# Transformer block: pooling with self-attention, cross-attention, SwiGLU feed-forward on 256 tokens

A Trainium2 kernel in Tile, and a series of changes to it. Each change is traced through the code, then its result is given.

Weights stream through `Stream`: a load fills a "raw" tile, which is split into a high and a low F32R part, and `three` adds high-high, high-low and low-high matmuls in PSUM. Several projections use a seven-product block scheme on sums and differences of quarters; the weight sums are built in DRAM tiles such as `sum_z` and `gs_z` by accumulating loads from `nc.gpsimd`. Normalised rows `h2` are transposed into `h2T` (split parts) and `h2f` (plain F32), and `make_forms` turns `h2f` into the row combinations `extra` that `Rows` uses for the two chunks named in `ROWS`. Most large activations share eleven slots of tag "a8" in pool `ap`. Slots, cross-engine waits and DRAM hazards are derived from tile accesses, and `tc.manual_schedule()` is entered before the work is issued.

## The inputs

The reference program's inputs, by name, type and shape:

~~~text
x: float32 [1, 256, 1024]
mem: float32 [1, 256, 1024]
w_in: float32 [1, 1024, 2048]
w_pool: float32 [1, 4, 128, 128]
pool_scale: float32 [1, 512]
w_out: float32 [1, 1024, 1024]
ln1_g: float32 [1, 1024]
ln1_b: float32 [1, 1024]
w_xq: float32 [1, 1024, 1024]
w_xkv: float32 [1, 1024, 2048]
w_xo: float32 [1, 1024, 1024]
ln2_g: float32 [1, 1024]
ln2_b: float32 [1, 1024]
w_gate: float32 [1, 1024, 2816]
w_up: float32 [1, 1024, 2816]
w_down: float32 [1, 2816, 1024]
ln3_g: float32 [1, 1024]
ln3_b: float32 [1, 1024]
~~~

## The kernel

This version passes the check below. Parts that the changes do not touch are left out, as marked.

~~~python
from contextlib import ExitStack
import concourse.bass as bass
import concourse.tile as tile
from concourse import mybir
from concourse.masks import make_identity
from concourse._compat import with_exitstack
F32 = mybir.dt.float32
F32R = mybir.dt.float32r
AF = mybir.ActivationFunctionType
OP = mybir.AluOpType
AX = mybir.AxisListType
P = 128
D = 1024
S = 256
T = S // P
KD = D // P
CW = 256
HD = 64
XH = 4
DFF = 2816
FB = DFF // P
NFC = DFF // CW
WINDOWS = (2, 4, 8, 16)
PADW = 16
ALPHA = 2.0 ** 0.25
EPS = 1e-5
NEG = -3.0e38
RAW_BUFS, W_BUFS, LATE_BUFS = 7, 8, 1
A8_BUFS = 11
PR_BUFS = 6
BUSY = 7
MIXED = (2, 0)
CROSSED = (0, 1)
SINGLE = (2, 3, 6, 7)
DOWN = (1, 2, 3, 4, 5, 6, 7, 8, 10, 0, 9)
SUMMED = DOWN[:-2]
LAST = DOWN[-2:]
ROWS = (5, 6)
ALL = slice(None)
CUT = 640
def r32(t):
    return t.bitcast(F32)
class Stream:
    def __init__(self, nc, raw_pool, pool):
        self.nc, self.raw_pool, self.pool = nc, raw_pool, pool
        self.fourth, self.held_raw = {}, {}
        self.src, self.raws, self.tiles, self.homes = [], [], [], []
# ... lines 48 to 50 left out
        self.cuts, self.casts = {}, {}
        self.homes_of, self.slots = {"ring": pool}, [[-1, "ring"] for _ in range(W_BUFS)]
        self.ahead, self.unsplit, self.apart = W_BUFS, [], False
    def add(self, src, parts=2):
        n = src.shape[1] // parts
        first = len(self.src)
        self.src += [src[:, i * n:(i + 1) * n, :] for i in range(parts)]
        return range(first, len(self.src))
    def add_fourth(self, src, of):
        number = len(self.src)
        self.src.append(src)
        self.fourth[number] = of
        self.held_raw[of] = number
        return number
    def before(self, number, load):
        self.loads.setdefault(number, []).append(load)
    def before_split(self, number, split):
        self.splits.setdefault(number, []).append(split)
    def fetch(self, upto, queue):
        while len(self.raws) < min(upto, len(self.src)):
# ... lines 71 to 76 left out
            else:
                raw = self.raw_pool.tile(self.shape(i), F32, tag="raw", name=f"w{i}r")
# ... lines 79 to 84 left out
    def shape(self, i):
        if i in self.fourth:
            i = self.fourth[i]
        return list(self.src[i].shape)
    def widen(self, kind, pool):
        self.homes_of[kind] = pool
        self.slots.append([-1, kind])
        self.ahead += 1
    def fetch_ahead(self):
        while len(self.raws) < len(self.src):
# ... lines 95 to 97 left out
            if len(waiting) >= RAW_BUFS:
                break
            self.fetch(i + 1, self.nc.sync)
    def narrow(self, kind):
        self.slots = [slot for slot in self.slots if slot[1] != kind]
        self.ahead -= 1
    def whole(self):
        return self.unsplit[0][0] if self.unsplit else len(self.tiles)
    def cast(self):
# ... lines 107 to 114 left out
        if kind in ("last", "acts"):
            _, n, width = shape = self.shape(i)
            both = self.homes_of[kind].tile([P, 2 * n, width], F32R, name=f"w{i}b", tag="a8")
            hi, lo = both[:, :n], both[:, n:]
        else:
            hi, lo = (self.homes_of[kind].tile(self.shape(i), F32R, name=f"w{i}{part}", **tag)
# ... lines 121 to 133 left out
    def low(self):
        if self.unsplit:
            i, hi, lo, s = self.unsplit.pop(0)
            self.nc.vector.tensor_sub(lo[:, :, s], self.raws[i][:, :, s], r32(hi[:, :, s]))
            self.fetch_ahead()
    def prepare(self, upto):
        while len(self.tiles) < min(upto, len(self.src)):
            self.cast()
        while self.whole() < min(upto, len(self.src)):
            self.low()
    def more(self, n=1):
        for _ in range(n):
            if len(self.tiles) < min(self.used + self.ahead, len(self.src)):
                self.cast()
    def next(self):
        if not self.held:
            self.prepare(min(self.used + self.ahead, len(self.tiles) + 1))
# ... lines 151 to 157 left out
    def parts_of(self, numbers, k):
        n = self.src[numbers[0]].shape[1]
        hi, lo = self.tiles[numbers[k // n]]
        return hi[:, k % n, :], lo[:, k % n, :]
    def rows(self, numbers):
        return sum(self.src[i].shape[1] for i in numbers)
    def done(self, numbers, k):
        n = self.src[numbers[0]].shape[1]
        if k % n == n - 1:
            self.used += 1
# ... lines 168 to 171 left out
):
    nc = tc.nc
    cp = ctx.enter_context(tc.tile_pool(name="const", bufs=1))
    dram = ctx.enter_context(tc.tile_pool(name="dram", bufs=1, space=bass.MemoryType.DRAM))
    rp = ctx.enter_context(tc.tile_pool(name="raw", bufs=RAW_BUFS, side="right"))
    wp = ctx.enter_context(tc.tile_pool(name="weights", bufs=W_BUFS))
    ap = ctx.enter_context(tc.tile_pool(name="acts", bufs=A8_BUFS))
    sp = ctx.enter_context(tc.tile_pool(name="small", bufs=3))
    pa = ctx.enter_context(tc.tile_pool(name="pacc", bufs=4, space=bass.MemoryType.PSUM))
    pb = ctx.enter_context(tc.tile_pool(name="pmisc", bufs=4, space=bass.MemoryType.PSUM))
    ctx.enter_context(tc.manual_schedule())
    early = ctx.enter_context(ExitStack())
    ep = early.enter_context(tc.tile_pool(name="early", bufs=1))
    def a8(name, dt=F32):
        return ap.tile([P, KD, S], dt, tag="a8", name=name)
    def bank(name):
        return pb.tile([P, 512], F32, tag="b", name=name)
    def accbank(name):
        return pa.tile([P, 512], F32, tag="acc", name=name)
    ws = Stream(nc, rp, wp)
    def cols(w, c):
        return ws.add(w[c])
    def rows(w, k0, c0, nk=1, width=D):
        return ws.add(w[k0 * P:(k0 + nk) * P, c0:c0 + width].rearrange("(k p) n -> p k n", p=P), 1)
    def block(w, at, shape):
        j, n = shape
        return w[at:at + P * j * n].rearrange("(p j n) -> p j n", p=P, j=j)
# ... lines 199 to 210 left out
    mix_z = dram.tile([P, 2, len(MIXED), 512], F32, name="mix_z")
    mix_w = dram.tile([P, len(MIXED), 512], F32, name="mix_w")
# ... lines 213 to 222 left out
    xo_z = dram.tile([P, 2, len(CROSSED), 512], F32, name="xo_z")
    xo_w = dram.tile([P, len(CROSSED), 512], F32, name="xo_w")
# ... lines 225 to 234 left out
    gs_z = dram.tile([P, 2, KD // 2, 512], F32, name="gs_z")
    gs_w = dram.tile([P, KD // 2, 512], F32, name="gs_w")
# ... lines 237 to 247 left out
    sum_z = dram.tile([P, 2, len(SUMMED), 512], F32, name="sum_z")
    sum_w = dram.tile([P, len(SUMMED), 512], F32, name="sum_w")
# ... lines 250 to 261 left out
    xt = ap.tile([P, T, D], F32, tag="a8", name="xt")
    class Both:
        def __init__(self, name):
            self.tiles = [ap.tile([P, KD // 2, 2, S], F32R, tag="a8", name=f"{name}{i}") for i in range(2)]
        def parts(self, k, n, ts=ALL):
            t, j = self.tiles[k // 4], k % 4
            return t[:, j:j + n, 0, ts], t[:, j:j + n, 1, ts]
        def pair(self, k, ts=ALL):
            t, j = self.tiles[k // 4], k % 4
            return t[:, j, 0, ts], t[:, j, 1, ts]
        def both(self, k):
            return self.tiles[k // 4][:, k % 4].rearrange("p a s -> p (a s)")
    xT, mT = Both("xT"), Both("mT")
    def load_x():
        for t in range(T):
            nc.sync.dma_start(xt[:, t, :], x[t * P:(t + 1) * P, :])
    xr = a8("xr")
    home = [ap.tile([P, 4, 512], F32, tag="a8", name=f"wr{i}") for i in range(2)]
    ws.homes = [home[0][:, n:n + 1, :] for n in range(4)]
    ws.homes += [home[1][:, 0:1, :], home[1][:, 1:2, :], home[1][:, 2:4, :]]
    def load_xt(k, n=2):
        nc.sync.dma_start(xr[:, k:k + n, :], block(x_t, k * P * S, (n, S)))
    def split_xt(k, n=2):
        split(*xT.parts(k, n), xr[:, k:k + n, :])
    mr = []
    def load_mem():
        mr.append(a8("mr"))
        nc.sync.dma_start(mr[0], mem_t)
    def split_mem(k):
        split(*mT.parts(k, 4), mr[0][:, k:k + 4, :])
    pool_w = ep.tile([P, 4 * P + 4], F32, name="pool_w")
    psc = pool_w[:, 4 * P:]
    def load_pool():
        nc.sync.dma_start(pool_w, w_pool)
    gb, gbs = {}, {}
    def load_norm(tag, i, v):
        def load():
            if i not in gbs:
                gbs[i] = ap.tile([P, 2, D], F32, tag="a8", name=f"gb{i}")
            gb[tag, i] = gbs[i][:, "gb".index(tag), :]
            nc.sync.dma_start(gb[tag, i], v[None, :].to_broadcast([P, D]))
        return load
    ws.before(c_v[3][0], load_mem)
    for i in c_gu[1][:1]:
        ws.cuts[i] = [(slice(0, 256), nc.sync), (slice(256, 512), nc.sync)]
    ws.before(c_xk[1][0], load_pool)
    ws.before(c_mix[0]["y"], load_x)
    def begin_mix():
        nc.sync.dma_start(mix_z, w_mix[:, 1:3])
        nc.sync.dma_start(mix_w, w_mix[:, 1])
    def load_first():
        gbs[1] = ap.tile([P, 2, D], F32, tag="a8", name="gb1")
        nc.sync.dma_start(gbs[1], ln1[None, :, :].to_broadcast([P, 2, D]))
        gb["g", 1], gb["b", 1] = (gbs[1][:, i, :] for i in range(2))
    ws.before(c_xk[1][1], begin_mix)
    def begin_cross():
        nc.sync.dma_start(xo_z, w_xs[:, 1:3])
        nc.sync.dma_start(xo_w, w_xs[:, 1])
    turned = cp.tile([P, 2, KD], F32, name="turned")
    ws.before(c_xq[1][0], lambda: nc.sync.dma_start(turned, ln2_t))
    ws.before(c_one[0][0], load_first)
    ws.before(c_one[1][0], begin_cross)
    ws.before(c_xone[0][0], lambda: nc.sync.dma_start(gs_z, w_gs[:, 1:3]))
    ws.before(c_xone[2][0], lambda: nc.sync.dma_start(gs_w, w_gs[:, 1]))
    ws.before(c_xq[2][0], load_norm("g", 2, ln2_g))
    ws.before(c_xo[0]["y"], load_norm("b", 2, ln2_b))
    ws.before(c_dn[5]["y"], load_norm("g", 3, ln3_g))
    ws.before(c_dn[5]["w"], load_norm("b", 3, ln3_b))
    THIRD = len(SUMMED) // 3
    def begin_sums(i):
        js = slice(i * THIRD, (i + 1) * THIRD)
        nc.sync.dma_start(sum_z[:, :, js], w_sum[:, 1:3, js])
    def begin_second(i):
        js = slice(i * THIRD, (i + 1) * THIRD)
        nc.sync.dma_start(sum_w[:, js], w_sum[:, 1, js])
    for i, c in enumerate((1, 2, 8)):
        ws.before(c_gu[c][0], lambda i=i: begin_sums(i))
        ws.before(c_gu[c][2], lambda i=i: begin_second(i))
    def add_to(dst, src):
        nc.gpsimd.dma_start(dst, src, accum_op=OP.add, max_dma_last_dim=8192)
    def add_quarters(i):
        js = slice(i * THIRD, (i + 1) * THIRD)
        add_to(sum_z[:, :, js], w_sum[:, 2:4, js])
        add_to(sum_w[:, js], sum_z[:, 1, js])
    ident = cp.tile([P, P], F32, name="ident")
    nc.vector.memset(ident, 0.0)
    make_identity(nc, ident, nomemset=True)
    ident_r = cp.tile([P, P], F32R, name="ident_r")
    nc.vector.tensor_copy(ident_r, ident)
    tri = ep.tile([P, S], F32, name="tri")
    nc.vector.memset(tri, 0.0)
    nc.gpsimd.affine_select(
        out=tri[:, P:], in_=tri[:, P:], compare_op=OP.is_ge, fill=NEG, base=0,
        pattern=[[-1, P]], channel_multiplier=1,
    )
    cnt = ep.tile([P, PADW], F32, name="cnt")
    nc.gpsimd.iota(cnt, pattern=[[1, PADW]], base=1, channel_multiplier=0,
                   allow_small_or_imprecise_dtypes=True)
    mhalf = cp.tile([P, 96], F32, name="mhalf")[:, 0:1]
    nc.vector.memset(mhalf, -0.5)
    upad = ep.tile([P, 4, PADW + S], F32, name="upad")
    nc.vector.memset(upad[:, :, :PADW], 0.0)
    fac = ep.tile([P, 4, PADW], F32, name="fac")
    def three(ps, w, y, start, stop, part=False):
        (wa, wb), (ya, yb) = w, y
        nc.tensor.matmul(ps, wa, ya, start=start, stop=False, skip_group_check=part)
        nc.tensor.matmul(ps, wa, yb, start=False, stop=False, skip_group_check=part)
        nc.tensor.matmul(ps, wb, ya, start=False, stop=stop, skip_group_check=part)
    def pair(hl, *ix):
        return hl[0][ix], hl[1][ix]
    def proj_both(pss, numbers, yT, group=KD):
        for k0 in range(0, KD, group):
            for k in range(k0, k0 + group):
                hi, _ = ws.get(numbers, k)
                for b, ps in enumerate(pss):
                    nc.tensor.matmul(ps, hi[:, b * P:(b + 1) * P], yT.both(k), start=k == 0, stop=False,
                                     skip_group_check=True)
                yield
            for k in range(k0, k0 + group):
                _, lo = ws.parts_of(numbers, k)
                for b, ps in enumerate(pss):
                    nc.tensor.matmul(ps[:, S:], lo[:, b * P:(b + 1) * P], yT.pair(k)[0], start=False,
                                     stop=k == KD - 1, skip_group_check=True)
                ws.done(numbers, k)
                if ws.pace == 1:
                    ws.next()
                yield
    def proj_n(pss, numbers, yT, last=True):
        for k in range(KD):
            for t, ps in pss.items():
                three(ps, yT.pair(k, slice(t * P, (t + 1) * P)), ws.get(numbers, k), k == 0, k == KD - 1)
            if last:
                ws.done(numbers, k)
            yield
    def proj_rows(acc, chunks, get, pieces, first, last, free, again=False):
        last_k = sum(ws.rows(numbers) for numbers in chunks) - 1
        k0 = 0
        for numbers in chunks:
            nk = ws.rows(numbers)
            for t in sorted({piece[0] for piece in pieces}):
                for j in range(nk):
                    k = k0 + j
                    y = pair(get(k), ALL, slice(t * P, (t + 1) * P))
                    hi, lo = ws.get(numbers, j)
                    for piece in pieces:
                        if piece[0] == t:
                            s = slice(*piece[1:])
                            three(acc[piece], y, (hi[:, s], lo[:, s]), first and k == 0, last and k == last_k,
                                  again)
                    if free and t == pieces[-1][0]:
                        ws.done(numbers, j)
                    yield
            k0 += nk
    def run(gen, n=None):
        while n is None or n > 0:
            if next(gen, gen) is gen:
                return False
            n = None if n is None else n - 1
        return True
    def split(h, l, ps):
        nc.scalar.copy(h, ps)
        nc.vector.tensor_sub(l, ps, r32(h))
    def split_scaled(h, l, ps, scale):
        nc.scalar.mul(h, ps, scale)
        nc.vector.scalar_tensor_tensor(l, ps, scale, r32(h), op0=OP.mult, op1=OP.subtract)
    def transpose_tok(dst, tok, t, k0, copy=None):
        ps = bank("tp")
        for k in range(4):
            nc.tensor.transpose(ps[:, k * P:(k + 1) * P], tok[:, (k0 + k) * P:(k0 + k + 1) * P], ident)
        ts = slice(t * P, (t + 1) * P)
        y = ps.rearrange("p (k t) -> p k t", k=4)
        split(*dst.parts(k0, 4, ts), y)
        if copy is not None:
            nc.scalar.copy(copy[:, k0:k0 + 4, ts], y)
    def transpose_unit(dst, tok, t, k0, y):
        ps = bank("tp")
        for k in range(4):
            nc.tensor.transpose(ps[:, k * P:(k + 1) * P], tok[:, (k0 + k) * P:(k0 + k + 1) * P], ident)
        y = y[:, k0:k0 + 4, t * P:(t + 1) * P]
        for k in range(4):
            nc.scalar.activation(y[:, k, :], ps[:, k * P:(k + 1) * P], AF.Identity,
                                 bias=turned[:, 1, k0 + k:k0 + k + 1], scale=turned[:, 0, k0 + k:k0 + k + 1])
        hi, lo = dst.parts(k0, 4, slice(t * P, (t + 1) * P))
        nc.scalar.copy(hi, y)
        yield
        nc.vector.tensor_sub(lo, y, r32(hi))
    qkT = a8("qkT")
    qT, kT = qkT[:, 0:4, :], qkT[:, 4:8, :]
    def keep_busy(n):
        ps = bank("busy")
        spark = nc.const_aps.tensor(0.0, [P, P], F32)
        for _ in range(n):
            nc.tensor.matmul(ps[:, :P], spark, spark, start=True, stop=True)
    qk = [(accbank if i < 4 else bank)(f"pqk{i}") for i in range(8)]
    def keep_qk(i):
# ... lines 457 to 460 left out
        else:
            nc.scalar.copy(dst, ps[:, S:])
            nc.vector.tensor_add(dst, ps[:, :S], dst)
    def product_qk(k):
        x_hi, x_lo = xT.pair(k)
        first, last = k == 0, k == KD - 1
        def part(i):
            hl = ws.parts_of(c_qk[k], i // 4)
            return [w[:, i % 4 * P:(i % 4 + 1) * P] for w in hl]
        def high(i):
            nc.tensor.matmul(qk[i], part(i)[0], xT.both(k), start=first, stop=False, skip_group_check=True)
        def low(i):
            nc.tensor.matmul(qk[i][:, S:], part(i)[1], x_hi, start=False, stop=last, skip_group_check=True)
        def apart(two):
            for y, at in ((x_hi, slice(0, S)), (x_lo, slice(S, 2 * S))):
                for i in two:
                    nc.tensor.matmul(qk[i][:, at], part(i)[0], y, start=y is x_hi, stop=False, skip_group_check=True)
# ... lines 478 to 526 left out
    def exps(dst, src, mx, sign=1.0):
        sm = sp.tile([P, 2], F32, name="sm", bufs=6)
# ... lines 529 to 531 left out
        return sm
    def scaled(dst, sm):
        nc.vector.reciprocal(sm, sm)
        for j in range(2):
            nc.vector.tensor_scalar(dst[:, j, :], dst[:, j, :], sm[:, j:j + 1], None, op0=OP.mult)
    def negmax(src):
        mx = sp.tile([P, 2], F32, name="mx", bufs=6)
        nc.vector.tensor_reduce(mx, src, op=OP.max, axis=AX.X, negate=True)
        return mx
    probs = {}
    def scores(hq, t):
# ... lines 543 to 551 left out
        for j in range(2):
            pr = sp.tile([P, 2, S], F32, name="pr", bufs=PR_BUFS)[:, :, :w]
            mx = sp.tile([P, 2], F32, name="mx", bufs=6)
# ... lines 555 to 561 left out
    cT = ap.tile([P, 2, 4, S], F32R, tag="a8", name="cT")
    forms = ap.tile([P, len(MIXED), 8, P], F32, tag="a8", name="forms")
    pts, mixed = {}, {}
    def home_of(k):
        if k in SINGLE:
            return cT[:, 0, SINGLE.index(k), :], cT[:, 1, SINGLE.index(k), :]
        i, f = MIXED.index(k // 2), 2 * (k % 2)
        return forms[:, i, f:f + 2, :].rearrange("p t s -> p (t s)"), None
    def add_forms(q, eng=nc.vector):
        eng.tensor_sub(q[..., 4:6, :], q[..., 0:2, :], q[..., 1:4:2, :])
        eng.tensor_sub(q[..., 6, :], q[..., 5, :], q[..., 0, :])
        eng.tensor_add(q[..., 7, :], q[..., 2, :], q[..., 6, :])
    def mix_forms(i):
        t = ap.tile([P, 2, 8, P], F32R, tag="a8", name=f"mix{i}")
        mixed[i] = t[:, 0], t[:, 1]
        split(*mixed[i], forms[:, i])
    def probs_t(hp):
# ... lines 579 to 585 left out
        sb = sp.tile([P, 2, 512], F32, name="sb", tag="pair", bufs=3)
# ... lines 587 to 590 left out
    vt = sp.tile([P, T, 512], F32, name="vt", tag="pair", bufs=3)
# ... lines 592 to 605 left out
    def windows(c):
        cur, n = upad[:, 2 * c:2 * c + 2, :], 1
        for j, g in enumerate((2 * c, 2 * c + 1)):
            while n < WINDOWS[g]:
                nxt = ep.tile([P, 2, PADW + S], F32, name="win", bufs=4)
# ... lines 611 to 614 left out
    def pool_diff(g):
        pl = upad[:, g, PADW:]
        nc.vector.scalar_tensor_tensor(pl, sums[g][:, PADW:], 1.0 / WINDOWS[g], pl, op0=OP.mult, op1=OP.subtract)
# ... lines 618 to 650 left out
    def do_xk():
        for c in range(4):
            pss = [accbank("pxk") for _ in range(2)]
            yield from proj_both(pss, c_xk[c], mT, KD if c else 4)
            left = sp.tile([P, 2, S], F32, name="xkl", tag="pr", bufs=PR_BUFS)
# ... lines 656 to 703 left out
    late = ctx.enter_context(tc.tile_pool(name="late", bufs=LATE_BUFS))
    rows_of = {}
    class Norm:
        def __init__(self, i, t, tok, dst=None):
            self.i, self.tok = i, tok
            if i not in rows_of:
                rows_of[i] = ap.tile([P, T, D], F32, tag="a8", name=f"r{i}")
            self.r = rows_of[i][:, t, :]
            self.dst = self.r if dst is None else dst
            self.st = sp.tile([P, 4, 6], F32, name="st")
            self.n = 0
        def add(self, c0, c1, acc):
            self.sum(c0, c1, acc)
            self.measure(c0, c1)
        def sum(self, c0, c1, acc):
            s = slice(c0, c1)
            nc.vector.scalar_tensor_tensor(self.r[:, s], self.tok[:, s], ALPHA, acc, op0=OP.mult, op1=OP.add)
# ... lines 721 to 726 left out
        def stats(self):
            self.mv = sp.tile([P, 2], F32, name="mv")
            nc.vector.bn_aggr(self.mv, self.st[:, :self.n, :])
            self.rs = sp.tile([P, 1], F32, name="rs")
            nc.gpsimd.tensor_tensor(self.rs, self.mv[:, 1:2], mhalf, op=OP.pow)
        def centre(self, c0, c1, src=None):
            s = slice(c0, c1)
            r = self.r[:, s]
            nc.vector.scalar_tensor_tensor(r, r if src is None else src, self.mv[:, 0:1], gb["g", self.i][:, s],
                                           op0=OP.subtract, op1=OP.mult)
        def scale(self, c0, c1):
            s = slice(c0, c1)
            nc.vector.scalar_tensor_tensor(self.dst[:, s], self.r[:, s], self.rs, gb["b", self.i][:, s],
                                           op0=OP.mult, op1=OP.add)
        def scale_rows(self, c0, c1):
            s = slice(c0, c1)
            nc.scalar.activation(self.dst[:, s], self.r[:, s], AF.Copy, bias=0.0, scale=self.rs)
        def add_bias(self, c0, c1):
            s = slice(c0, c1)
            nc.gpsimd.tensor_add(self.dst[:, s], self.dst[:, s], gb["b", self.i][:, s])
        def unit(self):
            for c0, c1 in HALVES:
                s = slice(c0, c1)
                nc.vector.tensor_scalar(self.r[:, s], self.r[:, s], self.mv[:, 0:1], self.rs,
                                        op0=OP.subtract, op1=OP.mult)
        def vectors(self):
            for c0, c1 in HALVES:
                s = slice(c0, c1)
                nc.vector.tensor_mul(self.r[:, s], self.r[:, s], gb["g", self.i][:, s])
                yield
                nc.vector.tensor_add(self.r[:, s], self.r[:, s], gb["b", self.i][:, s])
                yield
# ... lines 759 to 764 left out
    HALVES = ((0, 512), (512, D))
    PIECES = tuple((t, *half) for t in range(T) for half in HALVES)
    def until(gen):
        for got in gen:
            if got is not None:
                return got
    h1 = ap.tile([P, T, D], F32, tag="a8", name="h1")
    PLAN = {"y": ((0, 2, 2), (1, 3, 7)), "z": ((1, 5, 5), (0, 7, 4)), "w": ((0, 4, 3), (1, 6, 6))}
    mm = {n: accbank(f"m{n}") for n in (2, 3, 1, 6)}
    mm |= {n: bank(f"m{n}") for n in (5, 7, 4, 0)}
    def seven(m, numbers, forms, ahead=True):
        for what, j in (("y", 0), ("z", 0), ("y", 1), ("z", 1), ("o", 0), ("w", 0), ("w", 1)):
            for half, of, n, form in ([(0, 0, 1, 0), (1, 1, 1, 0)] if what == "o" else
# ... lines 778 to 788 left out
    class Shared:
        def __init__(self, norms, m):
            self.norms, self.m = norms, m
            self.sums = [sp.tile([P, 512], F32, name=name, tag="pr", bufs=PR_BUFS) for name in ("m1", "u2", "u3")]
        def residual(self, t, half, y):
            norm, s = self.norms[t], slice(*half)
            nc.vector.scalar_tensor_tensor(norm.r[:, s], norm.tok[:, s], ALPHA, y, op0=OP.mult, op1=OP.add)
        def combine(self, *rows):
            for _ in self.parts(*rows):
                pass
        def parts(self, *rows):
            m, (m1, u2, u3) = self.m, self.sums
            lower, upper = HALVES
# ... lines 802 to 816 left out
    def add(norm, c0, c1, acc):
        nc.vector.tensor_add(norm.r[:, c0:c1], acc, norm.r[:, c0:c1])
    def ones(m, numbers, get, ahead=True):
        if ahead:
            ws.prepare(ws.used + ws.ahead)
# ... lines 822 to 850 left out
    xv = [ap.tile([P, T, D], F32R, tag="a8", name=f"xv{i}") for i in range(2)]
# ... lines 852 to 867 left out
    def do_xq(h):
        pss = [(bank if h == 0 else accbank)("pxq") for _ in range(2)]
        yield from proj_both(pss, c_xq[h], h1T)
        xqT[h] = hi, lo = [sp.tile([P, 2, S], F32R, name=f"xq{i}", tag="pr", bufs=PR_BUFS) for i in range(2)]
        left = sp.tile([P, 2, S], F32, name="xql", tag="pr", bufs=PR_BUFS)
        for f, ps in enumerate(pss):
            nc.scalar.mul(hi[:, f], ps[:, :S], 256 ** -0.5)
            nc.vector.scalar_tensor_tensor(left[:, f], ps[:, :S], 256 ** -0.5, r32(hi[:, f]),
                                           op0=OP.mult, op1=OP.subtract)
            nc.vector.scalar_tensor_tensor(lo[:, f], ps[:, S:], 256 ** -0.5, left[:, f],
                                           op0=OP.mult, op1=OP.add)
    def xscores(h, home=None):
# ... lines 880 to 882 left out
        order += [(t, kk, q_lo, xkT[0]) for t in range(T) for kk in range(2)]
        for n, (t, kk, q, k) in enumerate(order):
            nc.tensor.matmul(ps[:, t, :], q[:, kk, t * P:(t + 1) * P], k[:, 2 * h + kk], start=n == 0,
                             stop=q is q_lo and kk == 1, skip_group_check=True)
        pr = sp.tile([P, 2, S], F32, name="xpr", tag="pr", bufs=PR_BUFS)
        xpr[h] = pr, exps(pr, ps, negmax(ps))
    def xscaled(h):
        pr, sm = xpr[h]
        scaled(pr, sm)
        xpr[h] = pr
    def xprobs_t(h, home=None):
        pp = (home or bank("xpt")).rearrange("p (s t) -> p s t", s=2)
# ... lines 895 to 897 left out
        st = sp.tile([P, 2, 2, S], F32R, name="xst", tag="pair", bufs=3)
        xpt[h] = st[:, 0], st[:, 1]
        split(*xpt[h], pp)
    def xattend(h, home=None):
# ... lines 902 to 906 left out
        if h in CROSSED:
            q = sp.tile([P, 8, P], F32, name="xforms", tag="pair", bufs=3)
            nc.scalar.copy(q[:, 0:4].rearrange("p (d t) s -> p d (t s)", d=2), po)
            add_forms(q)
            t = ap.tile([P, 2, 8, P], F32R, tag="a8", name=f"cross{h}")
# ... lines 912 to 914 left out
        if not others:
            others.append(ap.tile([P, 2, 4, S], F32R, tag="a8", name="others"))
        j = 2 * (h - len(CROSSED))
        split(others[0][:, 0, j:j + 2, :], others[0][:, 1, j:j + 2, :], po)
    ws.widen("late", late)
    ws.widen("last", late)
    ws.widen("acts", ap)
    ws.widen("acts", ap)
    xq = [do_xq(h) for h in range(XH)]
    run(xq[0], 3)
    ws.held = True
    run(xq[0])
    add_to(gs_z, w_gs[:, 2:4])
    ws.apart = True
    def more(n=1):
        for _ in range(n):
            ws.more()
            ws.low()
    more()
    run(xq[1], 7)
    ws.more()
    xscores(0)
# ... lines 937 to 939 left out
    run(xq[1])
    add_to(gs_w, gs_z[:, 1])
    run(xq[2], 3)
    xprobs_t(0)
# ... lines 944 to 966 left out
    def products(j, what, at):
        number = c_xo[j][what]
        ws.prepare(number + 1)
        hi, lo = ws.tiles[number]
        for half, n, form in at:
            three(xm[n], pair(crossed[j], ALL, form), (hi[:, half], lo[:, half]), j == 0, True, True)
    def other(k):
        return others[0][:, 0, k], others[0][:, 1, k]
    def first_rows(k, *pieces):
        return proj_rows({p: xm[2 + PIECES.index(p)] for p in pieces}, [c_xone[k]], lambda _: other(k), pieces,
                         False, True, False, True)
    h2T = Both("h2T")
    h2f = a8("h2f")
    h2 = ap.tile([P, T, D], F32, tag="a8", name="r2")
    rows_of[2] = h2
    norms = [Norm(2, t, h1[:, t, :]) for t in range(T)]
    shared = Shared(norms, xm)
    products(0, "y", PLAN["y"])
    ws.used += 1
    products(0, "o", [(0, 1, 0)])
    xprobs_t(2, homes[0])
    ws.more()
# ... lines 989 to 1010 left out
    warm = sp.tile([P, 40], F32, name="warm", bufs=1)[:, 0:1]
    nc.scalar.activation(warm, mhalf, AF.Silu, bias=0.0, scale=1.0)
    norm, second = norms[0], shared.parts(1)
    for piece in PIECES[:2]:
# ... lines 1015 to 1024 left out
    def last_rows():
        for j in range(2):
            products(j, "w", PLAN["w"][:1])
        ws.used += 2
        for piece, n in zip(PIECES[2:], (4, 0)):
            yield from proj_rows({piece: xm[n]}, c_xone, other, [piece], n == 0, True, piece == PIECES[-1], True)
            yield piece, xm[n]
    xo = last_rows()
    norm = norms[1]
    run(second)
    run(xo, 3)
    lower = transpose_unit(h2T, h2[:, 0, :], 0, 0, h2f)
    next(lower)
    add(norm, *HALVES[0], until(xo)[1])
# ... lines 1039 to 1053 left out
    def gated_parts(c):
        if c in SUMMED:
            t = (late if c == 8 else ap).tile([P, 2, 8, P], F32R, tag="a8", name=f"g{c}")
            gT[c] = t[:, 0], t[:, 1]
            return
        if not shared:
            shared.append(ap.tile([P, 2, 8, P], F32R, tag="a8", name="go"))
        j = LAST.index(c)
        gT[c] = tuple(shared[0][:, n, 4 * j:4 * j + 4] for n in range(2))
    def gated_pair(c, k, t):
        return pair(gT[c], ALL, 2 * k + t)
    sg0 = sp.tile([P, T, CW], F32, name="sg", tag="pr", bufs=PR_BUFS)
    def gated_row(t, ps):
        sg = sg0[:, t, :]
        nc.scalar.activation(sg, ps[:, :CW], AF.Silu, bias=0.0, scale=1.0)
        nc.vector.tensor_mul(sg, sg, ps[:, CW:])
    def gated_t():
        pt = bank("pgt").rearrange("p (f t) -> p f t", f=2)
        for t in range(T):
            for f in range(2):
                nc.tensor.transpose(pt[:, f, t * P:(t + 1) * P], sg0[:, t, f * P:(f + 1) * P], ident)
        gated_parts(0)
        split(gT[0][0], gT[0][1], pt.rearrange("p f (t s) -> p (f t) s", t=T))
    class Gated:
        def __init__(self, c, pss):
            self.c, self.pss = c, pss
            self.forms = sp.tile([P, 8, P], F32, name="sq", tag="pair", bufs=3)
            gate = self.forms[:, 0:4].rearrange("p (f t) s -> p f (t s)", f=2)
            self.sums = [gate, sp.tile([P, 2, S], F32, name="sg", tag="pr", bufs=PR_BUFS)]
        def add(self):
            for i, y in enumerate(self.sums):
                for f in range(2):
                    ps = self.pss[2 * i + f]
                    nc.scalar.copy(y[:, f, :], ps[:, S:])
                    nc.vector.tensor_add(y[:, f, :], ps[:, :S], y[:, f, :])
        def multiply(self):
            gate, up = self.sums
            nc.scalar.activation(gate, gate, AF.Silu, bias=0.0, scale=1.0)
            nc.vector.tensor_mul(gate, gate, up)
        def split(self):
            gated_parts(self.c)
            hi, lo = gT[self.c]
            q, n = self.forms, 4
            if self.c in SUMMED:
                n = 8
                add_forms(q)
            split(hi[:, :n], lo[:, :n], q[:, :n])
    def make_forms():
        q = h2f.rearrange("p (j f) (t s) -> p j f t s", f=2, t=2)
        at = {(f, t): q[:, :, f, t] for f in range(2) for t in range(2)}
        nc.vector.tensor_sub(at[1, 1], at[0, 1], at[1, 1])
        yield
        nc.vector.tensor_sub(at[0, 1], at[0, 0], at[0, 1])
        yield
        nc.vector.tensor_sub(at[0, 0], at[1, 1], at[0, 0])
        yield
        nc.vector.tensor_add(at[1, 0], at[1, 0], at[0, 0])
        yield
        for j in (0, 4):
            hi, lo = (y[:, j:j + 4] for y in extra)
            nc.scalar.copy(hi, h2f[:, j:j + 4])
            yield
            nc.vector.tensor_sub(lo, h2f[:, j:j + 4], r32(hi))
            yield
    FORM_AT = {6: (0, 0), 4: (0, 1), 7: (1, 0), 5: (1, 1)}
    def row_form(j, form):
        if form < 4:
            return h2T.pair(2 * j + form // 2, slice(form % 2 * P, (form % 2 + 1) * P))
        f, t = FORM_AT[form]
        return pair(extra, ALL, 2 * j + f, slice(t * P, (t + 1) * P))
    class Rows:
        def __init__(self):
            self.m = {n: accbank(f"g{n}") for n in (1, 2, 6, 7)}
            self.begun = set()
        def products(self):
            at = {"y": ((0, 2, 2), (1, 3, 7)), "z": ((0, 7, 4), (1, 5, 5)), "w": ((1, 6, 6), (0, 4, 3))}
            lasts = len(c_gs) - 1
            for j, numbers in enumerate(c_gs):
                if j in (0, lasts):
                    order = [("o", 0, 0), ("o", 1, 0)] * (j == 0) + [(w, 0, i) for i in range(2) for w in
                                                                    ("ywz" if j == 0 else "wzy")]
                else:
                    order = [(w, 0, i) for w in ("yowz" if j % 2 == 0 else "ywz") for i in range(2)]
                    order = [(w, i, 0) if w == "o" else (w, 0, i) for w, _, i in order]
                n_done = 0
                for what, i, k in order:
                    half, n, form = (i, 1, 0) if what == "o" else at[what][k]
                    number = numbers[what]
                    ws.prepare(number + 1)
                    hi, lo = ws.tiles[number]
                    if n not in self.m:
                        self.m[n] = bank(f"g{n}")
                    three(self.m[n], row_form(j + i if what == "o" else j, form), (hi[:, half], lo[:, half]),
                          n not in self.begun, True, True)
                    self.begun.add(n)
                    n_done += 1
                    if j not in (0, lasts) and n_done % 2 == 0:
                        ws.used += 1
                    if n_done == len(order) and j in (0, lasts):
                        ws.used += len(numbers)
                    if j == lasts:
                        self.leave(n)
                    ws.next()
                    yield
                if j == lasts - 1:
                    self.leave(1)
        def leave(self, n):
            m = self.m[n]
            if n == 1:
                self.sums = [sp.tile([P, 512], F32, name=f"row{i}", tag="pr", bufs=PR_BUFS) for i in range(4)]
                self.rows = ((self.sums[0], self.sums[1]), (self.sums[3], self.sums[2]))
            gate, up, u3, gate1 = self.sums
            if n == 1:
                nc.scalar.copy(gate, m)
            if n == 6:
                nc.vector.tensor_add(up, m, gate)
            if n == 7:
                nc.vector.tensor_add(u3, m, up)
            if n == 2:
                nc.vector.tensor_add(gate, m, gate)
                nc.scalar.activation(gate, gate, AF.Silu, bias=0.0, scale=1.0)
            if n == 4:
                nc.vector.tensor_add(gate1, m, u3)
                nc.scalar.activation(gate1, gate1, AF.Silu, bias=0.0, scale=1.0)
            if n == 5:
                nc.vector.tensor_sub(u3, m, u3)
                nc.vector.tensor_sub(up, m, up)
            if n == 3:
                nc.vector.tensor_add(up, m, up)
        def multiply(self):
            for gate, up in self.rows:
                nc.vector.tensor_mul(gate, gate, up)
        def transposed(self):
            self.pt = []
            for i in range(len(ROWS)):
                pt = bank("pgt").rearrange("p (f t s) -> p f t s", f=2, t=T)
                for f in range(2):
                    for t in range(T):
                        c = (2 * i + f) * P
                        nc.tensor.transpose(pt[:, f, t], self.rows[t][0][:, c:c + P], ident)
                self.pt.append(pt)
        def split(self):
            for c, pt in zip(ROWS, self.pt):
                q = sp.tile([P, 8, P], F32, name="sq", tag="pair", bufs=3)
                nc.scalar.copy(q[:, 0:4].rearrange("p (f t) s -> p f t s", f=2), pt)
                gated_parts(c)
                add_forms(q)
                split(*gT[c], q)
    first = [bank("pg") for t in range(T)]
    gu0 = proj_n({0: first[0]}, c_gu[0], h2T, False)
    run(gu0, 7)
    transpose_tok(h2T, h2[:, 1, :], 1, 0, h2f)
    run(gu0)
    ws.narrow("last")
    ws.narrow("acts")
    ws.ahead -= 1
    ws.ahead -= 1
    gated_row(0, first[0])
    transpose_tok(h2T, h2[:, 1, :], 1, 4, h2f)
    ws.held = False
    run(proj_n({1: first[1]}, c_gu[0], h2T))
    gated_row(1, first[1])
    left, rows, later = None, None, norms[0].vectors()
    extra = [pool.tile([P, KD, S], F32R, tag="a8", name=f"extra{i}") for i, pool in enumerate((late, ap))]
    more_forms = make_forms()
    for c in range(1, NFC):
        if c == ROWS[0]:
            run(more_forms)
            rows = Rows()
            gu = rows.products()
            run(gu, 3)
            left.multiply()
            run(gu, 3)
            left.split()
            gate = sp.tile([P, 2], F32, name="sm", bufs=6)
            nc.gpsimd.tensor_copy(gate, r32(gT[ROWS[0] - 1][1][:, 0, 0:2]))
            add_quarters(1)
            run(gu, 16)
            ws.held = True
            run(gu)
            ws.held = False
            left = rows
        if c in ROWS:
            continue
        pss = [(accbank if c % 2 else bank)("pg") for _ in range(4)]
        if c == 3:
            ws.ahead += 1
            ws.widen("spare", sp)
            add_quarters(0)
        if c == 7:
            add_quarters(2)
        gu = proj_both(pss, c_gu[c], h2T, KD if c < NFC - 3 else 4)
        run(gu, 2)
        if left:
            left.multiply()
        run(gu, 2)
        if c < ROWS[0]:
            run(more_forms, 2)
        if left and left is rows:
            run(gu, 3)
            left.transposed()
            left.split()
            run(later)
        elif left:
            left.split()
        else:
            run(gu, 4)
            gated_t()
        if c >= 2:
            run(gu, 7)
            ws.held = True
        run(gu)
        left = Gated(c, pss)
        left.add()
        ws.held = False
    ws.next()
    def store(t, y, c0, c1, queue=nc.sync):
        queue.dma_start(out[t * P:(t + 1) * P, c0:c1], y[:, c0:c1])
    m = {n: accbank(f"m{n}") for n in (1, 2, 3, 5)}
    m |= {n: bank(f"m{n}") for n in (7, 6, 4, 0)}
    begun = set()
    def into(n, y, w, cols=ALL, ps=None):
        three((m[n] if ps is None else ps)[:, cols], y, w, n not in begun, True, True)
        begun.add(n)
    def summed(c):
# ... lines 1279 to 1284 left out
        for what in order:
            number = c_dn[c][what]
            ws.prepare(number + 1)
            for half, of, n, form in plan[what]:
                into(n, pair(gT[of], ALL, form), tuple(a[:, half] for a in ws.tiles[number]))
                ws.next()
                yield
            ws.used += 1
            ws.next()
    QUARTERS = {2: (0, 0, 512), 3: (0, 512, D), 4: (1, 0, 512), 0: (1, 512, D)}
    def pieces():
        for group in (((2, 0, 512),), ((3, 0, 512),), ((4, 0, 512),), ((0, 0, 256),), ((0, 256, 512),)):
# ... lines 1297 to 1300 left out
            for c in LAST:
                for k, number in enumerate(c_dn[c]):
                    ws.prepare(number + 1)
                    for n, c0, c1 in group:
# ... lines 1305 to 1313 left out
    def down():
        for c in SUMMED:
            yield from summed(c)
# ... lines 1317 to 1324 left out
    rest = [sp.tile([P, CW], F32R, name=f"rest{i}", tag="pr", bufs=PR_BUFS) for i in range(2)]
# ... lines 1326 to 1350 left out
    diag = sp.tile([P, P], F32, name="diag", tag="pr", bufs=PR_BUFS)
# ... lines 1352 to 1362 left out
_INS = ["x", "x_t", "mem_t", "w_qkv", "w_u", "w_pool", "w_out", "w_mix", "ln1", "w_xq", "w_xk",
        "w_xkv", "w_xo", "w_xs", "ln2_g", "ln2_b", "ln2_t", "w_gu", "w_gs", "w_down", "w_sum", "ln3_g", "ln3_b"]
def kernel(**inputs):
# ... lines 1366 to 1371 left out
    def transposed(a):
        return a.reshape(S, KD, P).transpose(2, 1, 0)
    def chunks(w):
        return w.reshape(KD, P, -1, CW).transpose(2, 1, 0, 3)
    given["w_pool"] = np.concatenate([given["w_pool"].transpose(1, 0, 2).reshape(P, 4 * P),
                                      given["pool_scale"].reshape(4, P).T], axis=1)
    def blocks(a, groups):
        a = a.reshape(-1, P, a.shape[1])
        return np.concatenate([a[g].transpose(1, 0, 2).ravel() for g in groups])
# ... lines 1381 to 1390 left out
    def quarters(w, which):
        w = w.reshape(-1, 2, P, 2, 512)[list(which)]
        return np.stack([w[:, i, :, j].transpose(1, 0, 2) for i, j in ((1, 0), (1, 1), (0, 1), (0, 0))], axis=1)
# ... lines 1394 to 1398 left out
    for name in _INS:
        a = np.ascontiguousarray(given[name])
        arrays[f"in_{name}"] = a
        args.append(nc.dram_tensor(f"in_{name}", a.shape, mybir.dt.from_np(a.dtype), kind="ExternalInput").ap())
    args.append(nc.dram_tensor("out_0", (S, D), F32, kind="ExternalOutput").ap())
# ... lines 1404 to 1408 left out
~~~

## The check

Each version is built for the chip and then run in the instruction-level simulator with its race detector on. The run must end, and the outputs must be finite and agree with the reference within bounds. A version can fail by a data race (a PSUM bank conflict among them), a semaphore race, a deadlock, NaN or inf, wrong values, a read of memory that it has not written, or a refusal by the build. The simulator fills memory that was never written with NaN and refuses most reads of bytes that still belong to an earlier tile. Tile gives a tile its slot at its first write; tiles of one tag take their slots in the order in which the code first writes them, while other ready work may be reordered; a deadlock over slots is found when the kernel is built.

## Change 1, to the kernel above

~~~diff
--- before.py
+++ after.py
@@ -1253,9 +1253,11 @@
             run(gu, 3)
             left.transposed()
             left.split()
-            run(later)
+            run(later, 2)
         elif left:
             left.split()
+            if c > ROWS[-1]:
+                run(later, 2)
         else:
             run(gu, 4)
             gated_t()
~~~

The four steps of `later`, which finish row block 0 of `h2` through `norms[0].vectors()`, now run two at a time in successive chunks after `ROWS` instead of all at once. Two things are to be checked: whether every tile of tag "a8" first written before the last read of `gbs[2]` has another slot, and whether all four steps finish before the down projection's residual reads `h2`.

`load_norm` keeps gain and bias of norm 2 in one tile, `gbs[2]`, of tag "a8" in `ap`, and `A8_BUFS = 11`. All four steps of `vectors()` read it. The diff issues steps one and two at `c == 7`; three and four follow at `c == 8`, below `left.split()`. That split belongs to chunk 7 and first writes tile `g7`. By then `ap` holds `g1` to `g6` for the down projection, `go`, both `h2T` tiles, which chunks 8 to 10 read, `r2` and `gbs[2]`: 6 + 1 + 2 + 1 + 1 = 11.

So `nc.scalar.copy(h, ps)` into `g7` waits for the slot of `gbs[2]`. `nc.vector.tensor_sub(l, ps, r32(h))` waits for that copy. Steps three and four stand behind this subtraction on VectorE, whose instructions `tc.manual_schedule()` keeps in the order of the code. `gbs[2]` is released only after step four, so the circle is closed.

For the second place, the four steps end in the code at `c == 8`, ahead of `down()`. That order is right, but the slots deadlock before it matters.

Verdict: it deadlocks.

Result: the version deadlocked.

~~~text
DeadlockException: Deadlock detected!
Tile w120r_3049 (needed by I-3050, InstDMACopy from kernel.py::80) is waiting for a slot of tag 'raw' of pool 'raw' (bufs=7); all of that tag's slots are held by w113r_2865, w114r_2875, w115r_2887, w116r_2953, w117r_2967, w118r_2981, w119r_3009.
Tile g7_3029 (needed by I-3033, InstTensorCopy from kernel.py::422) is waiting for a slot of tag 'a8' of pool 'acts' (bufs=11); all of that tag's slots are held by g1_2340, g2_2458, g3_2580, g4_2694, g5_2921, g6_2929, gb2_1251, go_2247, h2T0_1827, h2T1_1828, r2_1830.
Tile pg_3218 (needed by I-3227, InstMatmult from kernel.py::377) is waiting for a slot of tag 'b' of pool 'pmisc' (bufs=4); all of that tag's slots are held by pg_3001, pg_3002, pg_3003, pg_3004.
[cut]
~~~

## Change 2, to the kernel above

~~~diff
--- before.py
+++ after.py
@@ -1214,7 +1214,7 @@
     run(proj_n({1: first[1]}, c_gu[0], h2T))
     gated_row(1, first[1])
     left, rows, later = None, None, norms[0].vectors()
-    extra = [pool.tile([P, KD, S], F32R, tag="a8", name=f"extra{i}") for i, pool in enumerate((late, ap))]
+    extra = [a8(f"extra{i}", F32R) for i in range(2)]
     more_forms = make_forms()
     for c in range(1, NFC):
         if c == ROWS[0]:
@@ -1225,9 +1225,6 @@
             left.multiply()
             run(gu, 3)
             left.split()
-            gate = sp.tile([P, 2], F32, name="sm", bufs=6)
-            nc.gpsimd.tensor_copy(gate, r32(gT[ROWS[0] - 1][1][:, 0, 0:2]))
-            add_quarters(1)
             run(gu, 16)
             ws.held = True
             run(gu)
@@ -1239,7 +1236,8 @@
         if c == 3:
             ws.ahead += 1
             ws.widen("spare", sp)
-            add_quarters(0)
+            for i in range(2):
+                add_quarters(i)
         if c == 7:
             add_quarters(2)
         gu = proj_both(pss, c_gu[c], h2T, KD if c < NFC - 3 else 4)
@@ -1253,9 +1251,9 @@
             run(gu, 3)
             left.transposed()
             left.split()
-            run(later)
         elif left:
             left.split()
+            run(later, 2)
         else:
             run(gu, 4)
             gated_t()
~~~

Both `extra` tiles now come from `ap`, `add_quarters(1)` moves to `c == 3` without its gate copy, and `later` runs two steps after `left.split()` in the `elif left` branch. Two things are to be checked: whether tag "a8" of `ap` has a free slot at each first write without waiting on later readers, and whether `begin_sums(1)` and `begin_second(1)` are issued before `add_quarters(1)` accumulates into their regions.

`make_forms` first writes the `extra` tiles in steps five and six, and chunks 1 to 4 run two steps each, so this happens at `c == 3`, just before `left.split()`. There `ap` holds two `h2T` tiles, `r2`, `h2f`, `gbs[2]`, `go` and `g1`, seven of eleven. The two `extra` tiles make nine and `g2` ten. `run(later, 2)` at `c == 2` and `c == 3` ends the reads of `gbs[2]`, and steps seven and eight at `c == 4` end those of `h2f`. With `g3` and `g4` ten tiles are needed. The products of `Rows` at `c == 5` end the reads of `extra`, so `g5` and `g6` again make ten and `g7` eleven. No first write waits on a later reader.

`begin_sums(1)` and `begin_second(1)` are attached to `c_gu[2][0]` and `c_gu[2][2]`, weights that chunk 2 consumes completely before `c == 3`. `sum_z` and `sum_w` are pool tiles, so the accumulations wait for those loads. With the call under `ROWS[0]` gone, thirds 0 and 1 are added at `c == 3` and third 2 at `c == 7`, once each.

Verdict: it passes the check.

Result: the version passed the check.

## Change 3, to the kernel above

~~~diff
--- before.py
+++ after.py
@@ -1202,14 +1202,14 @@
     first = [bank("pg") for t in range(T)]
     gu0 = proj_n({0: first[0]}, c_gu[0], h2T, False)
     run(gu0, 7)
-    transpose_tok(h2T, h2[:, 1, :], 1, 0, h2f)
+    transpose_tok(h2T, h2[:, 1, :], 1, 0)
     run(gu0)
     ws.narrow("last")
     ws.narrow("acts")
     ws.ahead -= 1
     ws.ahead -= 1
     gated_row(0, first[0])
-    transpose_tok(h2T, h2[:, 1, :], 1, 4, h2f)
+    transpose_tok(h2T, h2[:, 1, :], 1, 4)
     ws.held = False
     run(proj_n({1: first[1]}, c_gu[0], h2T))
     gated_row(1, first[1])
~~~

Both `transpose_tok` calls for row block 1 of `h2` drop the `copy` argument `h2f`. Two things are to be checked: whether every element of `h2f` that `make_forms` reads has been written before it, and whether `h2T` still receives its high and low parts for row block 1 before `proj_n` and `row_form` read them.

`h2f` has shape `[P, KD, S]`, and its second 128 columns belong to row block 1. In `transpose_tok` the line `nc.scalar.copy(copy[:, k0:k0 + 4, ts], y)` fills them, with `ts` from 128 to 256, under `if copy is not None`. Both calls for row block 1 now leave `copy` at `None`. `transpose_unit` is handed `h2f` for row block 0 and writes only columns `t * P:(t + 1) * P`, which are 0 to 128.

`make_forms` cuts `h2f` with "p (j f) (t s) -> p j f t s", so `at[f, 1]` is exactly the second 128 columns. Its first instruction, `nc.vector.tensor_sub(at[1, 1], at[0, 1], at[1, 1])`, run by `run(more_forms, 2)` at `c == 1`, reads both of these. Nothing has written them under this tile, so the bytes still belong to an earlier holder of the "a8" slot.

The second place holds: `split(*dst.parts(k0, 4, ts), y)` is unconditional, so `h2T` still gets both parts ahead of `proj_n` and `row_form`. The run stops at the read of `h2f`.

Verdict: it reads memory that it has not written, or goes out of bounds.

Result: the version read memory that it had not written, or went out of bounds.

~~~text
RuntimeError: Attempt to read data for sbuf tensor h2f_1829 (id: 302) accessed memory that's potentially conflicting with
  - xkTh_405 (line 186, id: 70)
~~~

## Change 4, to the kernel above

~~~diff
--- before.py
+++ after.py
@@ -1239,7 +1239,8 @@
         if c == 3:
             ws.ahead += 1
             ws.widen("spare", sp)
-            add_quarters(0)
+            for i in range(2):
+                add_quarters(i)
         if c == 7:
             add_quarters(2)
         gu = proj_both(pss, c_gu[c], h2T, KD if c < NFC - 3 else 4)
~~~

At `c == 3` the single call `add_quarters(0)` becomes a loop that calls `add_quarters(0)` and `add_quarters(1)`. Two things are to be checked: whether `begin_sums(1)` and `begin_second(1)` have been issued before the accumulation into `sum_z` and `sum_w` at `c == 3`, and whether each third of `sum_z` and `sum_w` receives its added terms exactly once over the whole loop.

`THIRD` is 9 // 3 = 3, so `add_quarters(1)` works on positions 3 to 5. Its base loads, `begin_sums(1)` and `begin_second(1)`, are attached to `c_gu[2][0]` and `c_gu[2][2]`. Chunk 2 consumes all of `c_gu[2]` before the loop reaches `c == 3`, so both loads have been issued, and the accumulations into the same DRAM tiles are ordered behind them. The first place holds.

For the count, thirds 0 and 1 are added at `c == 3` and third 2 at `c == 7`. The block under `if c == ROWS[0]`, that is `c == 5`, still has its own `add_quarters(1)`. Third 1 is therefore added twice.

Call `w_sum[:, 1]`, `w_sum[:, 2]` and `w_sum[:, 3]` of that third a, b and c. One call leaves a + b and b + c in `sum_z` and a + b + c in `sum_w`. The second call makes them a + 2b, b + 2c, and (a + b + c) + (b + 2c) = a + 2b + 3c. The down projection multiplies three chunks by these sums, every access properly ordered, and the output is wrong.

Verdict: it gives wrong values.

Result: the version gave wrong values.

~~~text
output 0 (1, 256, 1024): relative error 5.169e-01 (under 2e-2 is asked for); farthest at (0, 8, 715): -5.398215293884277 for 2.3218204975128174
~~~

## Change 5, on top of change 2

~~~diff
--- before.py
+++ after.py
@@ -437,7 +437,7 @@
         ps = bank("tp")
         for k in range(4):
             nc.tensor.transpose(ps[:, k * P:(k + 1) * P], tok[:, (k0 + k) * P:(k0 + k + 1) * P], ident)
-        y = y[:, k0:k0 + 4, t * P:(t + 1) * P]
+        y = sp.tile([P, 4, P], F32, name="turn", tag="pr", bufs=PR_BUFS)
         for k in range(4):
             nc.scalar.activation(y[:, k, :], ps[:, k * P:(k + 1) * P], AF.Identity,
                                  bias=turned[:, 1, k0 + k:k0 + k + 1], scale=turned[:, 0, k0 + k:k0 + k + 1])
@@ -924,7 +924,6 @@
     run(xq[0], 3)
     ws.held = True
     run(xq[0])
-    add_to(gs_z, w_gs[:, 2:4])
     ws.apart = True
     def more(n=1):
         for _ in range(n):
~~~

`transpose_unit` now writes its scaled rows to a new `turn` tile instead of the `y` it is passed, and `add_to(gs_z, w_gs[:, 2:4])` is removed. Two things are to be checked: whether row block 0 of `h2f` is written before `make_forms` reads it, and whether `gs_z` holds the required sums when `add_to(gs_w, gs_z[:, 1])` and the stream read it.

`transpose_unit` rebinds its parameter `y` to the new `turn` tile before its first use. The four `nc.scalar.activation` instructions write `turn`, and the high and low parts of `h2T` are made from it. No statement of the function now writes `h2f`, and `transpose_tok` copies into `h2f` only for row block 1, columns 128 to 256. At `c == 1`, `run(more_forms, 2)` issues two steps. The first reads `at[0, 1]` and `at[1, 1]`, which are written. The second, `nc.vector.tensor_sub(at[0, 1], at[0, 0], at[0, 1])`, reads `at[0, 0]`, columns 0 to 128 of the even blocks. Those bytes still belong to the previous holder of the slot, and the read is refused.

The second place has a fault too. `gs_z` keeps only `w_gs[:, 1:3]`, without `w_gs[:, 2:4]`, so `add_to(gs_w, gs_z[:, 1])` leaves `gs_w` short of `w_gs[:, 3]`. Wrong weights would enter the products of `Rows` at `c == 5` and show only when outputs are compared. The refused read at `c == 1` is met first.

Verdict: it reads memory that it has not written, or goes out of bounds.

Result: the version read memory that it had not written, or went out of bounds.

~~~text
RuntimeError: Attempt to read data for sbuf tensor h2f_1828 (id: 302) accessed memory that's potentially conflicting with
  - xv1_1266 (line 851, id: 218)
~~~
